# A change to a kernel

A Trainium2 kernel in raw Bass. Each change is traced through the code before it is run; then its result is given, and at the end why.

## The inputs

From the reference program:

~~~python
D_MODEL = 1024
BATCH = 1
SEQ = 1024
DEPTH = 1
DEC_BATCH = 8
DEC_SEQ = 8
PAST_LEN = 1024
PAGE_SIZE = 128
SB_HEADS = 8
SB_HEAD_DIM = 64
SB_WIDTH = SB_HEADS * SB_HEAD_DIM
Q_BLOCK = 128
SB_BIAS_INIT = -6.0
SSM_INNER = D_MODEL
SSM_HEAD_DIM = 64
SSM_HEADS = SSM_INNER // SSM_HEAD_DIM
SSM_GROUPS = 2
SSM_STATE = 128
CONV_WIDTH = 4
SSM_CHUNK = 128
CONV_DIM = SSM_INNER + 2 * SSM_GROUPS * SSM_STATE
PEER_HEADS = 8
PEER_KEYS = 128
PEER_EXPERTS = PEER_KEYS * PEER_KEYS
PEER_KEY_DIM = 256
PEER_TOPK = 16
PEER_TOKEN_BLOCK = 128
EPS = 1e-6
IN_SPLIT_SIZES = (SB_WIDTH, SB_WIDTH, SB_WIDTH, SSM_INNER, CONV_DIM, SSM_HEADS, D_MODEL, D_MODEL)
IN_PROJ_COLS = 3 * SB_WIDTH + SSM_INNER + CONV_DIM + SSM_HEADS + 2 * D_MODEL
kernel_name = 'hybrid_stickbreak_ssd_peer_decode_step'
~~~

The reference program's inputs, by name, type and shape:

~~~text
x_prompt: float32 [1, 1024, 1024]
x_sample: float32 [8, 8, 1024]
cache_k: float32 [1, 80, 128, 8, 64]
cache_v: float32 [1, 80, 128, 8, 64]
state_conv: float32 [1, 8, 3, 1536]
state_ssm: float32 [1, 8, 16, 64, 128]
page_table: int32 [8, 8]
c_prompt: float32 [1, 1024]
c_sample: float32 [8, 1024]
norm1_w: float32 [1, 1024]
norm2_w: float32 [1, 1024]
w_ada: float32 [1, 1024, 6144]
b_ada: float32 [1, 6144]
w_in: float32 [1, 1024, 6160]
sb_bias: float32 [1, 8]
conv_w: float32 [1, 4, 1536]
conv_b: float32 [1, 1536]
dt_bias: float32 [1, 16]
a_log: float32 [1, 16]
d_skip: float32 [1, 16]
ssm_norm_w: float32 [1, 1024]
w_br_attn: float32 [1, 512, 1024]
w_br_ssm: float32 [1, 1024, 1024]
w_out: float32 [1, 1024, 1024]
peer_w_query: float32 [1, 1024, 2048]
peer_keys1: float32 [1, 128, 128]
peer_keys2: float32 [1, 128, 128]
peer_u: float32 [1, 16384, 1024]
peer_v: float32 [1, 16384, 1024]
norm_f_w: float32 [1024]
~~~

## The kernel

This version passes the check below. Parts that the changes do not touch are left out, as marked.

~~~python
from contextlib import ExitStack, contextmanager
import numpy as np
import concourse.bass as bass
from concourse import mybir
ALU = mybir.AluOpType
ACT = mybir.ActivationFunctionType
AX = mybir.AxisListType
F32 = mybir.dt.float32
F16 = mybir.dt.float16
I32 = mybir.dt.int32
U32 = mybir.dt.uint32
P = 128
D = 1024
KC = D // P
SEQ = 1024
NSEQ = 8
LS = 8
# ... lines 18 to 21 left out
HEADS, HD = 8, 64
AW = HEADS * HD
SH, SP_ = 16, 64
# ... lines 25 to 34 left out
EH, TOPK, NK = 8, 16, 128
GRP = 4
NGRP = NK // GRP
TB = 32
TD = (TILES - 1) * P - TS
NTB = TD // TB
DSPLITS = ((0, TD // 2), (TD // 2, TD // 2))
ND = len(DSPLITS)
FULL = EH * TOPK
BLOCKS = 2
NROWS = BLOCKS * FULL
# ... lines 46 to 54 left out
V_STEPS = SWEPT
V_TAIL = 22
V_LATE = NK - V_STEPS - V_TAIL
# ... lines 58 to 60 left out
MOD_FIRST = 2 * KC
# ... lines 62 to 70 left out
    def __init__(self, eng, sem, passed=None):
        self.eng, self.sem, self.passed, self.base, self.n = eng, sem, passed, 0, 0
# ... lines 73 to 111 left out
def build(nc, a):
    with ExitStack() as top:
        taken = []
        def sem(name):
            taken.append(nc.alloc_semaphore(name=name))
            return taken[-1]
        def keep(name, shape, dt=F32):
            return top.enter_context(nc.sbuf_tensor(name, shape, dt))
# ... lines 120 to 133 left out
        with nc.sbuf_tensor("dt_tok", [P, TILES + 1, SH], F32) as s["dt_tok"]:
            with nc.sbuf_tensor("q", [HD, 2, SEQ], F32) as s["q"], nc.sbuf_tensor("k", [HD, 2, SEQ], F32) as s["k"], \
                    nc.sbuf_tensor("v_tok", [P, TILES + 1, AW], F32) as s["v_tok"]:
                with nc.sbuf_tensor("in_ring", [P, RING, KC, P], F32) as s["w_in"]:
                    s["w_in_loaded"] = [sem(f"w_in{u}") for u in range(RING)]
                    with nc.sbuf_tensor("x", [P, KC, T], F32) as s["x"]:
# ... lines 140 to 145 left out
            with nc.sbuf_tensor("y", [P, KC, T], F32) as s["y"]:
                ssd_phase(nc, a, s, sem)
                with nc.sbuf_tensor("x_again", [P, KC, T], F32) as s["x"]:
# ... lines 149 to 155 left out
        with nc.sbuf_tensor("u_chunks", [P, 4, KC, P], F32) as s["u"], \
                nc.sbuf_tensor("u_parts", [P, 2, 4, KC, P], F16) as s["u16"], \
                nc.sbuf_tensor("score_space", [P, 2 * 2 * EH * NK], F32) as s["scores"], \
                nc.sbuf_tensor("onehot_space", [P, 7 * SUB * NK], F16) as s["onehots"], \
                nc.sbuf_tensor("cand_space", [P, 2, EH, NCAND], F32) as s["cands"]:
            s["first"] = first_group(s)
            with nc.sbuf_tensor("h_parts", [P, 2, KC, T], F16) as s["h16"], \
                    nc.sbuf_tensor("row_top", [P, BLOCKS, 2 * EH, TOPK], F32) as s["row_top"], \
                    nc.sbuf_tensor("row_top_i", [P, BLOCKS, 2 * EH, TOPK], U32) as s["row_top_i"]:
# ... lines 165 to 181 left out
    def __init__(self, nc, sem, name, src, squares, s, psum, chunks=KC, rstd=None, splits=SPLITS):
# ... lines 183 to 206 left out
        def add(k, i):
            t0, n = self.splits[i]
            return pe.matmul(self.psum[:, i, 0:n], ones, self.sq[:, k, t0:t0 + n], start=(k == 0),
                             stop=(k == self.chunks - 1))
# ... lines 211 to 219 left out
    def vector(self, dve):
        for i, (t0, n) in enumerate(self.splits):
            dve.wait_ge(self.rooted, i + 1)
            r = self.rstd[:, t0:t0 + n]
            dve.reciprocal(r, r).then_inc(self.scaled, 1)
        dve.wait_ge(self.scaled, len(self.splits))
# ... lines 226 to 253 left out
    def __init__(self, nc, ctx, sem, name, tops, ring, spare=()):
        self.tops, self.ring = tops, ring
# ... lines 256 to 270 left out
    def vector(self, dve, turn, per, k, first=0):
        self.wait_loaded(dve, turn, per, k)
        dve.sem_inc(self.passed, 1)
        n = turn * per + (first + k)
        out = self.tops[:, n:n + 1] if isinstance(n, int) else self.tops[:, bass.ds(n, 1)]
        dve.tensor_reduce(out, self.buf[k % self.ring], AX.X, ALU.max, apply_absolute_value=True).then_inc(self.swept, 1)
class Turned:
    FILLS = 2
    def __init__(self, nc, ctx, sem, name, a, s, sweep, banks):
        self.a, self.s, self.sweep, self.banks = a, s, sweep, banks
        self.rows = ctx.enter_context(nc.sbuf_tensor(name + "_rows", [P, 2, D], F32))
# ... lines 282 to 288 left out
        at = k * self.FILLS + fill
# ... lines 290 to 298 left out
    def scalar(self, act, turn, per, k, fill, first=0):
        at, slot = k * self.FILLS + fill, k % 2
        if fill == 0:
            act.wait_ge(self.stored[slot], turn * (16 * per // 2) + 16 * (k // 2 + 1))
# ... lines 303 to 305 left out
        if fill == self.FILLS - 1:
# ... lines 307 to 310 left out
            act.dma_start(to, self.rows[:, slot, :]).then_inc(self.stored[slot], 16)
# ... lines 312 to 318 left out
class Scales:
    ROWS, N = 32, 3
# ... lines 321 to 369 left out
def ada_phase(nc, a, s, sem):
    N = 1 + NSEQ
    GROUP = 4
    GROUPS = MOD_FIRST // GROUP
    with ExitStack() as ctx:
        ring = ctx.enter_context(nc.sbuf_tensor("ada_ring", [P, MOD_FIRST, KC, P], F32))
        cond = ctx.enter_context(nc.sbuf_tensor("cond", [P, KC, N], F32))
        rows = ctx.enter_context(nc.sbuf_tensor("mod_rows", [N, MOD_FIRST, P], F32))
# ... lines 378 to 446 left out
def project_phase(nc, a, s, sem):
    TURNS = NCH // RING
    with ExitStack() as ctx:
        def sb(name, shape):
            return ctx.enter_context(nc.sbuf_tensor(name, shape, F32))
        ring, w_in = s["w_in"], s["w_in_loaded"]
# ... lines 453 to 494 left out
        v_sweep = Sweep(nc, ctx, sem, "proj_v", s["v_tops"], 4, sweep.buf)
        to_rows = Turned(nc, ctx, sem, "proj", a, s, sweep, [ps_v[:, :]])
        with nc.Block() as block:
# ... lines 498 to 507 left out
            def _(sp):
# ... lines 509 to 517 left out
                for u in range(2):
                    rows = slice(u * HD, (u + 1) * HD)
                    sp.dma_start(s["q"][:, u, :], a["proj"][0, rows, 0:SEQ]).then_inc(heads_in, 16)
                    sp.dma_start(s["k"][:, u, :], a["k_out"][0, rows, 0:SEQ]).then_inc(heads_in, 16)
# ... lines 522 to 667 left out
            def _(dve):
# ... lines 669 to 694 left out
                def convolve(c):
# ... lines 696 to 715 left out
                    dve.tensor_copy(out[:, 1:, :], raw_s[:, :, LS:LS + CW - 1]).then_inc(convolved, 1)
# ... lines 717 to 799 left out
def attend_phase(nc, a, s, sem):
    with ExitStack() as ctx:
        def sb(name, shape):
            return ctx.enter_context(nc.sbuf_tensor(name, shape, F32))
# ... lines 804 to 817 left out
        ROWS = 2 * LS
# ... lines 819 to 873 left out
        V_PASS = V_STEPS // (HEADS // 2)
        v_sweep = Sweep(nc, ctx, sem, "attend_v", s["v_tops"], 4)
# ... lines 876 to 884 left out
        with nc.Block() as block:
            @block.sync
            def _(sp):
# ... lines 888 to 895 left out
                def load(h, u):
                    row = h * HD if isinstance(h, int) else bass.ds(h * HD, HD)
                    rows = slice(row, row + HD) if isinstance(h, int) else row
                    sp.dma_start(q[:, u, :], q_rows[rows, 0:SEQ]).then_inc(qk_in[u], 16)
                    sp.dma_start(k[:, u, :], k_rows[rows, 0:SEQ]).then_inc(qk_in[u], 16)
# ... lines 901 to 957 left out
            def _(pe):
# ... lines 959 to 968 left out
                def past_scores(i, qs):
# ... lines 970 to 974 left out
                    for q in qs:
# ... lines 976 to 981 left out
                        rows = qz[:, i, q * P:(q + 1) * P]
# ... lines 983 to 1093 left out
            def _(dve):
# ... lines 1095 to 1101 left out
                def blocks():
# ... lines 1103 to 1113 left out
                    for g in range(2):
                        rows = slice(g * HD, (g + 1) * HD)
# ... lines 1116 to 1141 left out
                def sample(i, u, n):
# ... lines 1143 to 1150 left out
                    if step == at["soften"]:
# ... lines 1152 to 1155 left out
                        dve.tensor_copy(later_s[:, NPAGE - 1, :].rearrange("p (q g l) -> p g q l", g=2, l=LS),
                                        soft_new[:, heads, :].rearrange("p g (q l) -> p g q l", l=LS))
# ... lines 1158 to 1166 left out
                def head(i, u):
# ... lines 1168 to 1212 left out
                    for n in range(NSTEP):
# ... lines 1214 to 1219 left out
                        if u * NSTEP + n in V_SWEEP_AT:
                            v_sweep.vector(dve, i, V_PASS, V_SWEEP_AT[u * NSTEP + n])
# ... lines 1222 to 1228 left out
            def _(act):
# ... lines 1230 to 1250 left out
                def keep_values(i):
                    act.wait_ge(op_done, i * 2 + 2)
                    for e in range(2):
                        rows = slice(e * HD, e * HD + ROWS)
                        ins = act.copy(o_rows[rows, :, :], op[rows, :].rearrange("p (x d) -> p x d", d=P))
                    ins.then_inc(o_kept, 1)
                def take_past(i):
# ... lines 1258 to 1260 left out
                    for g in range(2):
                        rows = slice(g * HD, (g + 1) * HD)
                        to = o_s[rows, at, :].rearrange("p o (x e l) -> p (o x) e l", e=2, l=LS)
                        ins = act.copy(to, src[rows, :, :, g * LS:(g + 1) * LS])
# ... lines 1265 to 1285 left out
                def load_v(i, k):
                    g = i * (V_PASS // GRP) + k // GRP
                    src = a["v"][g, :, k % GRP, :] if isinstance(i, int) else a["v"][
                        bass.ds(g, 1), :, k % GRP, :].rearrange("o p d -> p (o d)")
                    v_sweep.load_turn(act, i, V_PASS, k, src)
                def head(i, u):
# ... lines 1292 to 1303 left out
                    def weigh(n):
                        _, _, off = STEPS[n]
                        act.wait_ge(weighted, base + n + 1)
                        if n >= 2:
                            act.wait_ge(pv_done, base + n - 1)
                        act.activation(wgt[:, n % 2, off:HALF], zs[:, n % 4, off:HALF], ACT.Exp,
                                       bias=bias).then_inc(w_ready, 1)
                    def take(half, after):
                        act.wait_ge(pv_done, base + after)
                        rows = slice(half * HD, (half + 1) * HD)
                        act.copy(out[rows, u, :], os_[rows, :]).then_inc(o_taken, 1)
                    log(0)
                    act.wait_ge(o_out[u], (i + 1) * 32)
                    for n in range(1, NSTEP):
                        log(n)
                        weigh(n - 1)
# ... lines 1320 to 1324 left out
                    weigh(NSTEP - 1)
# ... lines 1326 to 1335 left out
def ssd_phase(nc, a, s, sem):
    with ExitStack() as ctx:
        def sb(name, shape):
            return ctx.enter_context(nc.sbuf_tensor(name, shape, F32))
        def ps(name, cols):
            return ctx.enter_context(nc.psum_tensor(name, [P, cols], F32))
# ... lines 1342 to 1345 left out
        st = sb("st", [P, D])
# ... lines 1347 to 1350 left out
        xdt_ = sb("xdt", [P, 2, SH, SP_])
        xend_ = sb("xend", [P, 2, SH, SP_])
# ... lines 1353 to 1355 left out
        grow_ = sb("grow", [P, 2, SH, P])
# ... lines 1357 to 1366 left out
        grown, seg_exp, tail_in, y_done, st_done, taken = (
            sem("grown"), sem("seg_exp"), sem("tail_in"), sem("y_done"), sem("st_done"), sem("ssd_taken"))
# ... lines 1369 to 1380 stand in the diff
        HALF_RING = RING // 2
        mod_ps = acs_ps[0:1 + NSEQ, :]
# ... lines 1383 to 1386 left out
        h1 = sb("h1", [P, 2, D])
        def heads(t, g):
            return t[:, g * PER_G:(g + 1) * PER_G, :]
        with nc.Block() as block:
            @block.sync
            def _(sp):
# ... lines 1393 to 1406 left out
                for c in range(TILES + 1):
# ... lines 1408 to 1410 left out
                        sp.dma_start(ring[:, :, :, :],
                                     a["w_ada"][at:at + RING].rearrange("c p k m -> p c k m")).then_inc(ada_in, 16)
# ... lines 1413 to 1429 stand in the diff
            @block.tensor
            def _(pe):
# ... lines 1432 to 1460 left out
                def results(c, heads_):
# ... lines 1462 to 1467 left out
                    for h in heads_:
                        rows, k = (h % 2) * SP_, h // 2
                        out = y_ps[rows:rows + SP_, k * P:(k + 1) * P]
                        pe.matmul(out, xdt_[:, r, h, :], seg_[:, r, h, :], start=True, stop=False)
                        mm = pe.matmul(out, st[:, h * SP_:(h + 1) * SP_], grow_[:, r, h, :], start=False, stop=True)
# ... lines 1473 to 1527 left out
                xdt, seg, grow, xend, btok = (x[:, 0] for x in (xdt_, seg_, grow_, xend_, btok_))
                pe.wait_ge(tail_in, TILES + 1)
                for h in range(SH):
                    rows, c = (h % 2) * SP_, h // 2
# ... lines 1532 to 1542 stand in the diff
                    pe.wait_ge(own_b, q + 1)
                    if q:
                        pe.wait_ge(s_free, q)
# ... lines 1546 to 1577 left out
            def _(dve):
# ... lines 1579 to 1587 left out
                for rows, t in ((P, slice(0, TILES)), (TS, slice(TILES, TILES + 1))):
                    dt = s["dt_tok"][0:rows, t, :]
                    link.link(dve.tensor_tensor(dt, dt, dta[0:rows, t, :], ALU.max))
                    w = neg_a[0:rows, :].unsqueeze(1).to_broadcast([rows, t.stop - t.start, SH])
                    link.link(dve.scalar_tensor_tensor(dta[0:rows, t, :], dt, -1.0, w, ALU.mult, ALU.mult))
# ... lines 1593 to 1595 left out
                def start(c, n):
# ... lines 1597 to 1601 left out
                    for g in range(NG):
                        ins = dve.tensor_tensor(
                            heads(xdt_[:, r], g)[0:n],
                            xt_ps[0:n, g * 512:(g + 1) * 512].rearrange("p (h k) -> p h k", k=SP_),
                            s["dt_tok"][0:n, c, g * PER_G:(g + 1) * PER_G].unsqueeze(2).to_broadcast([n, PER_G, SP_]),
# ... lines 1607 to 1623 left out
                def scale(c, n):
                    r = c % 2
                    grow = grow_[:, r]
                    if n == P:
                        link.link(dve.tensor_copy(decay_[:, r, :], grow[:, :, P - 1]))
                    else:
                        own = grow[:, :, 0:n].rearrange("p h (q l) -> p h q l", l=LS)[:, :, :, LS - 1]
                        link.link(dve.tensor_copy(growth[:, :, :], own))
                    for g in range(NG):
                        ct = xc[:, c % 3, KC + NG + g, 0:n].unsqueeze(1).to_broadcast([P, PER_G, n])
                        x = heads(grow, g)[:, :, 0:n]
# ... lines 1635 to 1654 left out
                def prepare(c):
# ... lines 1656 to 1661 left out
                    dve.tensor_tensor(xend_[:, r, :, :], xdt_[:, r, :, :],
                                      end[:, :].unsqueeze(2).to_broadcast([P, SH, SP_]),
                                      ALU.mult).then_inc(tail_in, 1)
                def finish(c):
                    dve.wait_ge(y_done, c + 1)
                    st3 = st[:, :].rearrange("p (h k) -> p h k", k=SP_)
                    link.link(dve.tensor_tensor(st3, st3, decay_[:, c % 2, :].unsqueeze(2).to_broadcast([P, SH, SP_]),
# ... lines 1669 to 1681 left out
                xdt, seg, grow, xend, btok = (x[:, 0] for x in (xdt_, seg_, grow_, xend_, btok_))
# ... lines 1683 to 1690 left out
                last = seg[0:n, :, 0:n].rearrange("p h (q l) -> p h q l", l=LS)[:, :, :, LS - 1]
                pick = h1[0:n, 0, 0:SH * NSEQ].rearrange("p (h q) -> p h q", q=NSEQ)
# ... lines 1693 to 1696 left out
                dve.tensor_tensor(xend[0:n, :, :], xdt[0:n, :, :],
                                  end[0:n, :].unsqueeze(2).to_broadcast([n, SH, SP_]), ALU.mult).then_inc(tail_in, 1)
                for q in range(NSEQ):
                    slot = q % 2
                    if q >= 2:
                        dve.wait_ge(st_done, TILES + q - 1)
# ... lines 1703 to 1712 stand in the diff
                dve.wait_ge(y_done, TILES + 1)
                close(TILES, slice(SEQ, T), n)
                dve.wait_ge(taken, TILES + 3)
def add_gated(dve, link, dst, gate, src, src_sample, spare):
# ... lines 1717 to 1719 left out
    own = dst[:, SEQ:T].rearrange("p (q l) -> p q l", l=LS)
    g = gate[:, 1:].unsqueeze(2).to_broadcast([P, NSEQ, LS])
    link.link(dve.tensor_tensor(spare, src_sample.rearrange("p (q l) -> p q l", l=LS), g, ALU.mult))
    return dve.tensor_tensor(own, own, spare, ALU.add)
def merge_phase(nc, a, s, sem):
    with ExitStack() as ctx:
        def sb(name, shape):
            return ctx.enter_context(nc.sbuf_tensor(name, shape, F32))
# ... lines 1728 to 1733 left out
        spare = sb("spare", [P, 2, NSEQ, LS])
# ... lines 1735 to 1755 left out
        with nc.Block() as block:
# ... lines 1757 to 1764 left out
            def _(sp):
# ... lines 1766 to 1778 left out
                for u in range(2):
                    sp.wait_ge(br_taken, (KC - 2 + u + 1) * NS)
                    sp.dma_start(wb[:, u, :, :], a["w_out"][u]).then_inc(out_in[u], 16)
                with sp.Fori(1, KC // 2) as i:
                    for u in range(2):
                        sp.wait_ge(mix_done, (i - 1) * (2 * NS) + (u + 1) * NS)
                        sp.dma_start(wb[:, u, :, :], a["w_out"][i * 2 + u]).then_inc(out_in[u], 16)
# ... lines 1786 to 1789 left out
            def _(pe):
# ... lines 1791 to 1795 left out
                with pe.Fori(0, KC // 2) as i:
                    for u in range(2):
                        pe.wait_ge(br_in[u], (i + 1) * 64)
                        for j, (t0, n) in enumerate(SPLITS):
# ... lines 1800 to 1806 left out
                        for j, (t0, n) in enumerate(SPLITS):
# ... lines 1808 to 1816 left out
                with pe.Fori(0, KC // 2) as i:
                    for u in range(2):
                        pe.wait_ge(out_in[u], (i + 1) * 16)
                        pe.wait_ge(mix_taken, i * 2 + u + 1)
                        for j, (t0, n) in enumerate(SPLITS):
# ... lines 1822 to 1843 left out
            def _(dve):
# ... lines 1845 to 1858 left out
                with dve.Fori(0, KC // 2) as i:
                    for u in range(2):
                        dve.wait_ge(br_in[u], (i + 1) * 64)
                        for j, (t0, n) in enumerate(SPLITS):
# ... lines 1863 to 1872 left out
                with dve.Fori(0, KC // 2) as i, link.turns(i, KC // 2, 2):
                    for u in range(2):
# ... lines 1875 to 1879 left out
                        src = [(t0, ps[:, u * NS + j, 0:min(n, SEQ - t0)]) for j, (t0, n) in enumerate(SPLITS)]
# ... lines 1881 to 1887 left out
def query_phase(nc, a, s, sem):
    with ExitStack() as ctx:
        def sb(name, shape, dt=F32):
            return ctx.enter_context(nc.sbuf_tensor(name, shape, dt))
        K2, NT, RQ, WIDE = 2 * EH, TILES + 1, 4, 2
        keys = sb("keys", [P, 2, NK])
        wq = s["scores"][:, :].rearrange("p (c k e) -> p c k e", c=RQ, k=KC)
        wq16 = s["onehots"][:, 0:4 * D].rearrange("p (c x k e) -> p c x k e", c=2, x=2, k=KC)
        qh = s["onehots"][:, 4 * D:4 * D + 4 * T].bitcast(F32).rearrange("p (c t) -> p c t", c=2)
# ... lines 1897 to 1908 left out
        scales = Scales(nc, sb, sem, s, scale_ps)
        S_H, S_U, S_W = 0, 1, 2
# ... lines 1911 to 1918 stand in the diff
                for n in range(V_LATE):
                    at = NK - V_LATE + n
                    v_sweep.load(pool, n, a["v"][at // GRP, :, at % GRP, :])
            @block.sync
            def _(sp):
# ... lines 1924 to 1928 left out
                for c in range(K2):
                    if c + RQ < K2:
                        if c < WIDE:
                            sp.wait_ge(q_done, (c + 1) * NS)
                        else:
                            sp.wait_ge(wq_split, c - WIDE + 1)
# ... lines 1935 to 1938 left out
                for r in range(2):
                    sp.wait_ge(sc_out[r], 16 * K2 // 2)
            @block.tensor
            def _(pe):
                def queries(c, beside=None):
                    if c < WIDE:
                        pe.wait_ge(wq_in[c], 16)
                    else:
                        pe.wait_ge(h_split, KC)
                        pe.wait_ge(wq_split, c - WIDE + 1)
                    for q, (t0, n) in enumerate(SPLITS):
                        at = c * NS + q
                        pe.wait_ge(q_taken, at + 1)
                        for k in range(KC):
                            if c < WIDE:
# ... lines 1954 to 1961 left out
                def scores(c):
                    pe.wait_ge(q_taken, 4 + (c + 1) * NS)
                    for b, (t0, t1) in enumerate(BANK):
# ... lines 1965 to 1975 left out
                for c in range(2, K2):
                    queries(c, lambda: scores(c - 1))
                scores(K2 - 1)
            @block.scalar
            def _(act):
                def take(c):
                    if c >= 2:
                        act.wait_ge(sc_done, (c - 1) * 3)
                    for q, (t0, n) in enumerate(SPLITS):
                        at = c * NS + q
                        act.wait_ge(q_done, at + 1)
                        unit = units[:, Q_UNIT:Q_UNIT + 1] if c >= WIDE else 1.0
                        act.activation(qh[:, c % 2, t0:t0 + n], q_ps[:, at % 4, 0:n], ACT.Copy,
                                       scale=unit).then_inc(q_taken, 1)
                def lead_part(c):
                    act.wait_ge(wq_in[c % RQ], 16 * (c // RQ + 1))
                    if c >= WIDE + 2:
# ... lines 1993 to 2000 left out
                lead_part(WIDE)
                take(1)
                lead_part(WIDE + 1)
                for c in range(WIDE, K2):
                    take(c)
                    if c + 2 < K2:
                        lead_part(c + 2)
                    if c < WIDE + 2:
                        k = c - WIDE
# ... lines 2010 to 2013 left out
            def _(dve):
                link = Chain(dve, chain)
                def take(c):
                    if c >= 2:
                        dve.wait_ge(sc_out[c % 2], 16 * (c // 2))
                    for b, (t0, t1) in enumerate(BANK):
# ... lines 2020 to 2068 left out
                def rest_part(c):
                    dve.wait_ge(wq_hi, c - WIDE + 1)
# ... lines 2071 to 2077 left out
                rest_part(WIDE)
                take(0)
                rows_top(0)
                rest_part(WIDE + 1)
                for c in range(1, K2):
                    if WIDE < c < WIDE + 3:
                        k = c - WIDE - 1
                        dve.wait_ge(s["u_hi"], k + 1)
                        dve.scalar_tensor_tensor(u16[:, 1, k, :, :], u[:, k, :, :], units[:, U_SCALE:U_SCALE + 1],
                                                 u16[:, 0, k, :, :], ALU.mult, ALU.subtract).then_inc(s["u_split"], 1)
                    take(c)
# ... lines 2089 to 2096 stand in the diff
U_SCALE, DOT_UNIT, A_SCALE, A_UNIT, V_SCALE, V_UNIT, W_SCALE, Q_UNIT = range(8)
class Spot:
    def __init__(self, i, n):
        self.i, self.n = i, n
    def chunk(self, per=1, off=0, to=1):
        n = (self.n + off) // to * per
        return n if self.i is None else self.i * (TURN // to * per) + n
def dots_phase(nc, a, s, sem):
    with ExitStack() as ctx:
        def sb(name, shape, dt=F32):
            return ctx.enter_context(nc.sbuf_tensor(name, shape, dt))
        K2, HK = 2 * EH, EH * TOPK
        sc, rest_sc = (s["scores"][:, x * K2 * NK:(x + 1) * K2 * NK].rearrange("p (c n) -> p c n", n=NK)
                       for x in range(2))
        top_d = sb("top", [P, K2, TOPK])
        top_id = sb("top_i", [P, K2, TOPK], U32)
        top_f = sb("top_f", [P, K2, TOPK], F16)
# ... lines 2114 to 2118 left out
        hit = s["scores"][:, K2 * NK:].bitcast(F16).rearrange("p (e x j) -> p e x j", e=2, j=TOPK)
# ... lines 2120 to 2132 left out
        gl = sb("gelu", [P, 2, TD])
        RR = 4
        spare = sb("u_rows_in", [P, RR - 1, D])
        row = [s["rstd"][:, 0:D]] + [spare[:, r, :] for r in range(RR - 1)]
# ... lines 2137 to 2139 left out
        ps = ctx.enter_context(nc.psum_tensor("dot_ps", [P, ND, 512], F32))
        w_ps = ctx.enter_context(nc.psum_tensor("w_ps", [P, 4, 512], F32))
# ... lines 2142 to 2148 stand in the diff
        rows_kept, row_dotted, row_acted = sem("rows_kept"), sem("row_dotted"), sem("row_acted")
        tok_turned, tok_taken = sem("h_tok_turned"), sem("h_tok_taken")
# ... lines 2151 to 2158 left out
        EARLY = NTB - P // 2 // TB
# ... lines 2160 to 2181 left out
        def due(x, q):
            slot = x * ND + q
            return [n for n in range(WG) if 4 + n * 28 // WG == slot]
        def due_last(x, q):
            slot = x * ND + q
            return [n for n in range(WG // 2) if 2 + n * 7 // (WG // 2) == slot]
# ... lines 2188 to 2193 left out
        assert sum(ROWS_FIRST) + (DENSE - 1) * sum(ROWS_TURN) + sum(ROWS_TAIL) == NROWS, (
            sum(ROWS_FIRST), sum(ROWS_TURN), sum(ROWS_TAIL))
        with nc.Block() as block:
            @block.sync
            def _(sp):
# ... lines 2199 to 2223 left out
                for r in range(2):
                    sp.wait_ge(w_out[r], 16 * (EARLY // 2 + 1))
# ... lines 2226 to 2230 left out
                for r in range(2):
                    sp.wait_ge(g_out[r], 16 * GRP // 2)
                sp.dma_start(group["g"], a["g"][0:GRP].rearrange("e p t -> p e t")).then_inc(g_in, 16)
                for r in range(2):
                    sp.wait_ge(w_out[r], 16 * (NTB // 2 + 1))
                load_w(EARLY, NTB)
# ... lines 2237 to 2247 left out
            def _(pe):
# ... lines 2249 to 2275 left out
                def dots(at, beside=None):
                    pe.wait_ge(u_split, at.chunk(off=1))
                    for q, (t0, n) in enumerate(DSPLITS):
# ... lines 2279 to 2315 left out
            def _(act):
# ... lines 2317 to 2323 left out
                def gelu(at, beside=None):
                    r = at.n % 2
                    if at.i is not None or at.n >= 2:
                        act.wait_ge(g_out[r], at.chunk(16, 0, 2))
                    for q, (t0, n) in enumerate(DSPLITS):
# ... lines 2329 to 2334 left out
                    act.dma_start(a["g"][at.chunk()], gl[:, r, :]).then_inc(g_out[r], 16)
# ... lines 2336 to 2343 left out
                def weights(t, n):
                    r = (n // 8) % 2
                    if n % 8 == 0:
                        act.wait_ge(w_out[r], t * 32 + 16 * (n // 16 + 1))
# ... lines 2348 to 2352 left out
                    if n % 8 == 7:
                        act.wait_ge(w_taken, t * WG + (n + 1 + 4))
                        act.dma_start(a["w"][t * 4 + n // 8], w_stage[:, r, :, :]).then_inc(w_out[r], 16)
# ... lines 2356 to 2368 left out
                for r in range(2):
                    act.sem_inc(w_out[r], 16)
# ... lines 2371 to 2400 left out
                for x in range(TAIL):
# ... lines 2402 to 2417 left out
                    if x == TAIL - 2:
                        lead_v(1)
# ... lines 2420 to 2428 stand in the diff
                g = pick[:, 2, :].rearrange("p (h k) -> p h k", k=TOPK)
                chosen = top_f[:, :, :].rearrange("p (h e) k -> p h e k", e=2)
# ... lines 2431 to 2454 left out
                def select(t, piece):
# ... lines 2456 to 2458 left out
                    if piece == 0:
                        dve.wait_ge(sc_in, d * 16 + 16)
                        dve.sem_inc(passed, 1)
                        largest8(top, 0, sc, K2)
# ... lines 2463 to 2465 left out
                    if piece == 2:
                        places8(top_i, top, 0, sc, rest_sc, range(EH, K2))
                    if piece == 3:
# ... lines 2469 to 2471 left out
                        largest8(top, 8, rest_sc, K2)
                    if piece == 4:
                        apart()
                        places8(top_i, top, 8, rest_sc, None, range(K2))
# ... lines 2476 to 2492 left out
                    if piece == 10:
# ... lines 2494 to 2497 left out
                        for n, (by, op) in enumerate(((4, ALU.logical_shift_right), (15, ALU.bitwise_and),
# ... lines 2499 to 2583 left out
                rows = iter(range(NROWS))
                def dot_rows(n):
                    for _ in range(n):
                        dot_row(next(rows))
# ... lines 2588 to 2635 left out
                def rest_v(at, j):
                    dve.wait_ge(v_hi, at + 1)
                    dve.scalar_tensor_tensor(group["v_part"](1, j), group["v"][:, j, :],
                                             units[:, V_SCALE:V_SCALE + 1], group["v_part"](0, j), ALU.mult,
                                             ALU.subtract).then_inc(v_split, 1)
                def weigh(j):
                    if j == 0:
                        dve.wait_ge(g_in, 16)
                        dve.wait_ge(w_in, 32)
                    x = group["w"][:, :, j, :]
                    dve.tensor_tensor(x, x, by_block(group["g"][:, j, :]), ALU.mult).then_inc(weighed, 1)
                def rest_a(j):
                    dve.wait_ge(a_hi, j + 1)
                    dve.scalar_tensor_tensor(by_block(group["a"][:, 1, j, :]), group["w"][:, :, j, :],
# ... lines 2650 to 2659 stand in the diff
                dve.wait_ge(row_acted, 1)
                dve.tensor_tensor(s["row_coef"][:, :], row_dot[:, :], s["row_gate"][:, :], ALU.mult)
def sums_phase(nc, a, s, sem):
    with ExitStack() as ctx:
        def sb(name, shape, dt=F32):
            return ctx.enter_context(nc.sbuf_tensor(name, shape, dt))
        group = s["first"]
        w = [group["w"], sb("w_groups", [P, NTB, GRP, TB])]
        gl = group["g"]
        v = [group["v"], sb("v_group", [P, GRP, D])]
        v16_odd = sb("v_parts", [P, 2, GRP, D], F16)
# ... lines 2671 to 2674 left out
        spare = sb("rows_in", [P, RR - 1, D])
        row = [s["rstd"][:, 0:D]] + [spare[:, r, :] for r in range(RR - 1)]
# ... lines 2677 to 2729 left out
        with nc.Block() as block:
            @block.sync
            def _(sp):
# ... lines 2733 to 2737 left out
                                 a["w"][:, :, cols, :].rearrange("b p e t -> p b (e t)")).then_inc(w_in[r], 16)
                def load_g(g):
# ... lines 2740 to 2745 stand in the diff
                    for k in range(KC):
                        if k == 0:
# ... lines 2748 to 2772 left out
            def _(pe):
# ... lines 2774 to 2784 left out
                def total(g, r, i):
                    pe.wait_ge(v_split, g * GRP + GRP)
                    pe.wait_ge(a_split, g * GRP + GRP)
                    for m in range(KC):
                        for q, (t0, n) in enumerate(DSPLITS):
# ... lines 2790 to 2812 left out
                for k in (0, *range(DVE_ADDS + 1, KC)):
# ... lines 2814 to 2817 left out
                    for q, (t0, n) in enumerate(DSPLITS):
# ... lines 2819 to 2823 left out
            def _(act):
# ... lines 2825 to 2837 left out
                        lead_a(g, r, j)
                def turn(g, r, i):
                    if not isinstance(g, int) or g < LAST:
# ... lines 2841 to 2846 stand in the diff
                    x = back_ps.rearrange("p (k t) -> p k t", t=P)
                    k = slice(b % 2 * 4, (b % 2 + 1) * 4)
                    act.copy(big[b // 2][:, k, :], x).then_inc(back_taken, 1)
# ... lines 2850 to 2870 left out
            def _(dve):
                link = Chain(dve, chain)
                def weigh(g, r, i, js):
                    for j in js:
                        if j == 0:
                            dve.wait_ge(w_in[r], i * 16 + 16)
                            dve.wait_ge(g_in, g * 16)
                        x = w[r][:, :, j, :]
                        dve.tensor_tensor(x, x, flat(gl[:, j, :]), ALU.mult).then_inc(weighed, 1)
                def rest_v(g, r, js):
                    for j in js:
                        dve.wait_ge(v_hi, g * GRP + j + 1)
                        dve.scalar_tensor_tensor(v_part(r, 1, j), v[r][:, j, :], units[:, V_SCALE:V_SCALE + 1],
                                                 v_part(r, 0, j), ALU.mult, ALU.subtract).then_inc(v_split, 1)
                def rest_a(g, r, js):
                    for j in js:
                        dve.wait_ge(a_hi, g * GRP + j + 1)
                        dve.scalar_tensor_tensor(flat(a16[r][:, 1, j, :]), w[r][:, :, j, :],
                                                 units[:, A_SCALE:A_SCALE + 1], flat(a16[r][:, 0, j, :]),
                                                 ALU.mult, ALU.subtract).then_inc(a_split, 1)
                def add(g, m):
                    for q, (t0, n) in enumerate(DSPLITS):
                        at = m * ND + q
                        if held(at) and g < LAST:
                            continue
                        dve.wait_ge(sum_done, (g + 1) * PER + at + 1)
                        x = acc[:, m, t0:t0 + n]
                        if g == 0 or held(at):
                            ins = dve.tensor_scalar(x, ps[:, bank(at), 0:n], sum_unit[:, :], None, ALU.mult)
                        else:
                            ins = dve.scalar_tensor_tensor(x, ps[:, bank(at), 0:n], sum_unit[:, :], x, ALU.mult,
                                                           ALU.add)
                        ins.then_inc(held_taken if held(at) else sum_taken, 1)
                def add_row(n):
                    dve.wait_ge(row_in[n % RR], 16 * (n // RR + 1))
                    dve.wait_ge(row_added, n + 1)
# ... lines 2907 to 2917 stand in the diff
                        if more:
                            if m < 2:
                                weigh(n, o, k, (2 * m, 2 * m + 1))
                            elif m < 4:
                                rest_v(n, o, (2 * m - 4, 2 * m - 3))
                            elif m < 6:
                                rest_a(n, o, (2 * m - 8, 2 * m - 7))
# ... lines 2925 to 2939 left out
                def gated_rows():
                    dve.wait_ge(back_taken, BACKS)
                    own = acc[:, :, SEQ:T].rearrange("p k (q l) -> p k q l", l=LS)
                    gate = s["mod"][:, 5 * KC:6 * KC, 1:].unsqueeze(3).to_broadcast([P, KC, NSEQ, LS])
# ... lines 2944 to 2969 left out
                for k in range(KC):
                    x = acc[:, k, :]
                    dve.scalar_tensor_tensor(x, x, s["par"][:, W_NF + k:W_NF + k + 1], s["rstd"][:, :], ALU.mult,
# ... lines 2973 to 2978 stand in the diff
                    pool.indirect_dma_start(
                        row[n % RR], None, a["v"].rearrange("g p j d -> (g p j) d"),
# ... lines 2981 to 2984 left out
                for i, n in enumerate((4, 2)):
# ... lines 2986 to 2989 left out
OUTS = {
    "y_out": (P, KC, T), "k_out": (4, P, T), "v_out": (T, AW), "conv_out": (P, 12, 1 + NSEQ, CW - 1),
    "ssm_out": (1 + NSEQ, NST, D),
# ... lines 2993 to 3000 left out
def laid_out(i):
    x = np.concatenate([i["x_prompt"][0], i["x_sample"].reshape(TS, D)])
    c = np.concatenate([i["c_prompt"], i["c_sample"]])
    w = i["w_in"][0]
    ends = np.cumsum([0, AW, AW, AW, D, CONV, SH, D, D])
    q, k, v, z, xbc, dt, ga, gs = (w[:, ends[n]:ends[n + 1]] for n in range(8))
    par = np.concatenate([
        channels(i["norm1_w"][0]), channels(i["norm2_w"][0]), channels(i["norm_f_w"]),
        channels(i["ssm_norm_w"][0]), channels(np.repeat(i["d_skip"][0], SP_)), channels(i["b_ada"][0]),
# ... lines 3010 to 3013 left out
    return {
# ... lines 3015 to 3023 left out
        "state_ssm": i["state_ssm"][0].reshape(NSEQ, D, NST).transpose(0, 2, 1),
# ... lines 3025 to 3029 left out
        "w_out": chunked(i["w_out"][0]),
# ... lines 3031 to 3033 left out
        "v": i["peer_v"][0].reshape(NK, NGRP, GRP, D).transpose(1, 0, 2, 3),
    }
SCRATCH = {"proj": (NCH, P, T), "o": (AW, T), "x_mid": (P, KC, T), "w": (NTB, P, NK, TB)}
def kernel(**inputs):
# ... lines 3038 to 3050 left out
    y = r["y_out"].transpose(2, 1, 0).reshape(T, D)
# ... lines 3052 to 3054 left out
    ssm = r["ssm_out"].transpose(0, 2, 1).reshape(1 + NSEQ, SH, SP_, NST)
    return (
        y[None, :SEQ], y[SEQ:].reshape(NSEQ, LS, D),
        k[:SEQ].reshape(1, 1, SEQ, HEADS, HD), v[:SEQ].reshape(1, 1, SEQ, HEADS, HD),
        conv[None, :1], ssm[None, :1],
        k[SEQ:].reshape(1, NSEQ, LS, HEADS, HD), v[SEQ:].reshape(1, NSEQ, LS, HEADS, HD),
        conv[None, 1:], ssm[None, 1:],
    )
~~~

## The check

Each version is built for the chip and then run in the instruction-level simulator with its race detector on. The run must end, and the outputs must be finite and agree with the reference within bounds. A version can fail by a data race, a semaphore race, a deadlock, NaN or inf, wrong values, a read of memory that it has not written, or a refusal by the build. The simulator fills memory that was never written with NaN and refuses most reads of bytes that still belong to an earlier tile.

## Change 1, to the kernel above

~~~diff
--- before.py
+++ after.py
@@ -1369,12 +1369,12 @@
         b_ready, acs_done, dta_ready = sem("b_ready"), sem("acs_done"), sem("dta_ready")
         dt_act = sem("dt_act")
         chain = sem("ssd_chain")
-        h0_in, st_out = [sem(f"h0_in{u}") for u in range(2)], [sem(f"st_out{u}") for u in range(2)]
+        h0_in, st_out = [sem(f"h0_in{u}") for u in range(3)], [sem(f"st_out{u}") for u in range(2)]
         last_out = sem("last_out")
         own_b, s_free = sem("own_b"), sem("s_free")
         const, par = s["const"], s["par"]
         ident = const[:, C_ID:C_ID + P]
-        h0 = sb("h0", [P, 2, D])
+        h0 = sb("h0", [P, 3, D])
         bseq = sb("bseq", [P, 2, NG, NST])
         growth = sb("growth", [P, SH, NSEQ])
         ring = sb("ada_rest", [P, RING, KC, P])
@@ -1413,17 +1413,17 @@
                     if c + 2 <= TILES:
                         load_x(c + 2)
                     load_z(c)
+                def load_state(q):
+                    sp.dma_start(h0[:, q % 3, :], a["state_ssm"][q]).then_inc(h0_in[q % 3], 16)
+                for q in range(3):
+                    load_state(q)
                 sp.wait_ge(taken, TILES + 2)
                 sp.dma_start(a["ssm_out"][0], st[:, :]).then_inc(last_out, 16)
                 for q in range(NSEQ):
-                    if q >= 2:
-                        sp.wait_ge(s_free, q - 1)
-                    sp.dma_start(h0[:, q % 2, :], a["state_ssm"][q]).then_inc(h0_in[q % 2], 16)
-                    if q >= 1:
-                        sp.wait_ge(s_free, q)
-                        sp.dma_start(a["ssm_out"][q], h1[:, (q - 1) % 2, :]).then_inc(st_out[(q - 1) % 2], 16)
-                sp.wait_ge(s_free, NSEQ)
-                sp.dma_start(a["ssm_out"][NSEQ], h1[:, (NSEQ - 1) % 2, :]).then_inc(st_out[(NSEQ - 1) % 2], 16)
+                    sp.wait_ge(s_free, q + 1)
+                    if q + 3 < NSEQ:
+                        load_state(q + 3)
+                    sp.dma_start(a["ssm_out"][q + 1], h1[:, q % 2, :]).then_inc(st_out[q % 2], 16)
                 for u in range(2):
                     sp.wait_ge(st_out[u], 16 * (NSEQ // 2))
                 sp.wait_ge(last_out, 16)
@@ -1532,11 +1532,11 @@
                     pe.matmul(y_ps[rows:rows + SP_, c * P:c * P + n], xdt[0:n, h, :], seg[0:n, h, 0:n],
                               start=(c % 4 == 0), stop=True, skip_group_check=True)
                 for q in range(NSEQ):
-                    pe.wait_ge(h0_in[q % 2], 16 * (q // 2 + 1))
+                    pe.wait_ge(h0_in[q % 3], 16 * (q // 3 + 1))
                     for h in range(SH):
                         rows, c = (h % 2) * SP_, h // 2
                         mm = pe.matmul(y_ps[rows:rows + SP_, c * P + q * LS:c * P + (q + 1) * LS],
-                                       h0[:, q % 2, h * SP_:(h + 1) * SP_], grow[:, h, q * LS:(q + 1) * LS],
+                                       h0[:, q % 3, h * SP_:(h + 1) * SP_], grow[:, h, q * LS:(q + 1) * LS],
                                        start=False, stop=True, skip_group_check=True)
                     if q == NSEQ - 1:
                         mm.then_inc(y_done, 1)
@@ -1703,10 +1703,10 @@
                         dve.wait_ge(st_out[slot], 16 * (q // 2))
                     dve.tensor_scalar(bseq[0:n, slot, :, :], btok[0:n, :, :], mask[:, q:q + 1], None,
                                       ALU.mult).then_inc(own_b, 1)
-                    dve.wait_ge(h0_in[slot], 16 * (q // 2 + 1))
+                    dve.wait_ge(h0_in[q % 3], 16 * (q // 3 + 1))
                     link.link(dve.tensor_tensor(
                         h1[:, slot, :].rearrange("p (h k) -> p h k", k=SP_),
-                        h0[:, slot, :].rearrange("p (h k) -> p h k", k=SP_),
+                        h0[:, q % 3, :].rearrange("p (h k) -> p h k", k=SP_),
                         growth[:, :, q].unsqueeze(2).to_broadcast([P, SH, SP_]), ALU.mult))
                     dve.wait_ge(st_done, TILES + q + 1)
                     dve.tensor_tensor(h1[:, slot, :], h1[:, slot, :], st_ps[:, 0:1024], ALU.add).then_inc(s_free, 1)
@@ -1911,8 +1911,8 @@
         h, h16, u, u16, units = s["h"], s["h16"], s["u"], s["u16"], s["units"]
         BANK = ((0, 4), (4, 8), (8, 9))
         v_sweep = Sweep(nc, ctx, sem, "query_v", s["v_tops"], 2)
-        V_PASS = V_LATE // (K2 - WIDE)
-        assert V_LATE == V_PASS * (K2 - WIDE)
+        V_FROM, V_STEPS_Q = 2, 11
+        V_AT = [V_LATE * c // V_STEPS_Q for c in range(V_STEPS_Q + 1)]
         with nc.Block() as block:
             @block.gpsimd
             def _(pool):
@@ -2089,8 +2089,9 @@
                     if WIDE + 2 <= c + 3 < K2:
                         rest_part(c + 3)
                     rows_top(c)
-                    for k in range(V_PASS if WIDE <= c + 1 < K2 else 0):
-                        v_sweep.vector(dve, 0, 2, (c + 1 - WIDE) * V_PASS + k, NK - V_LATE)
+                    if V_FROM <= c < V_FROM + V_STEPS_Q:
+                        for k in range(V_AT[c - V_FROM], V_AT[c - V_FROM + 1]):
+                            v_sweep.vector(dve, 0, 2, k, NK - V_LATE)
 GATE_UP = 4096.0
 LOW = -3.0e38
 A_BITS = 28
@@ -2142,7 +2143,7 @@
         pick_ps = ctx.enter_context(nc.psum_tensor("pick_ps", [P, 512], F32))
         side_ps = ctx.enter_context(nc.psum_tensor("side_ps", [P, 512], F32))
         dot_done, gelu_done = sem("dot_done"), sem("gelu_done")
-        g_out = [sem(f"g_out{r}") for r in range(2)]
+        g_out = s["g_out"] = [sem(f"g_out{r}") for r in range(2)]
         w_out = [sem(f"w_out{r}") for r in range(2)]
         sc_in, tile_read = sem("sc_in"), sem("tile_read")
         row_in = [sem(f"u_row_in{r}") for r in range(RR)]
@@ -2420,9 +2421,6 @@
                         lead_v(GRP - 1)
                         act.wait_ge(row_dotted, NROWS)
                         act.activation(row_dot[:, :], row_dot[:, :], ACT.Gelu_apprx_tanh).then_inc(row_acted, 1)
-                for r in range(2):
-                    act.wait_ge(g_out[r], 16 * NK // 2)
-                    act.wait_ge(w_out[r], 16 * (NTB // 2 + 1))
             @block.vector
             def _(dve):
                 link = Chain(dve, chain)
@@ -2650,10 +2648,10 @@
                                              units[:, A_SCALE:A_SCALE + 1], by_block(group["a"][:, 0, j, :]), ALU.mult,
                                              ALU.subtract).then_inc(a_split, 1)
                 rest_v(0, 0)
+                for j in range(GRP):
+                    weigh(j)
                 rest_v(1, 1)
                 rest_v(2, GRP - 1)
-                for j in range(GRP):
-                    weigh(j)
                 rest_v(3, 2)
                 for j in range(GRP):
                     rest_a(j)
@@ -2740,6 +2738,8 @@
                     cols = slice(g * GRP, (g + 1) * GRP) if isinstance(g, int) else bass.ds(g * GRP, GRP)
                     sp.dma_start(gl[:, :, :], a["g"][cols, :, :].rearrange("e p t -> p e t")).then_inc(g_in, 16)
                 sp.sem_inc(w_in[0], 16)
+                for r in range(2):
+                    sp.wait_ge(s["g_out"][r], 16 * NK // 2)
                 load_w(1, 1)
                 load_v(1, 1)
                 def load_x():
@@ -2841,6 +2841,8 @@
                         parts(g + 1, 1 - r, i + r)
                 act.sem_inc(v_hi, GRP)
                 act.sem_inc(a_hi, GRP)
+                for r in range(2):
+                    act.wait_ge(s["g_out"][r], 16 * NK // 2)
                 rounds(act, turn)
                 def take_back(b):
                     act.wait_ge(back_done, b + 1)
@@ -2907,11 +2909,25 @@
                     to, x = big[n // FULL], row[n % RR].rearrange("p (k d) -> p k d", d=P)
                     dve.scalar_tensor_tensor(to, x, s["row_coef"][:, n:n + 1], to, ALU.mult,
                                              ALU.add).then_inc(row_added, 1)
+                def first_turn(m, rows, n, o, k):
+                    for at, x in enumerate(rows):
+                        if 2 + at * (KC - 2) // len(rows) == m:
+                            add_row(x)
+                    if m == KC // 2:
+                        weigh(n, o, k, range(GRP))
+                    if m == KC // 2 + 1:
+                        rest_v(n, o, range(GRP))
+                    if m == KC // 2 + 2:
+                        rest_a(n, o, range(GRP))
                 def turn(g, r, i):
                     more = g < LAST
                     n, o, k = g + 1, 1 - r, i + r
                     rows = range(NROWS * g // WORKED, NROWS * (g + 1) // WORKED) if g < WORKED else ()
                     for m in range(KC):
+                        if g == 0:
+                            add(g, m)
+                            first_turn(m, rows, n, o, k)
+                            continue
                         for at, x in enumerate(rows):
                             if at * KC // len(rows) == m:
                                 add_row(x)
@@ -2973,6 +2989,8 @@
                                              ALU.mult).then_inc(y_ready, 1)
             @block.gpsimd
             def _(pool):
+                for r in range(2):
+                    pool.wait_ge(s["g_out"][r], 16 * NK // 2)
                 def fetch_row(n):
                     if n >= RR:
                         pool.wait_ge(row_added, n - RR + 1 + 1)
~~~

### Trace

1. Hunks in order.
 - ssd declarations: `h0_in` goes from 2 to 3 semaphores and `h0` from `[P, 2, D]` to `[P, 3, D]`, +4096 bytes per partition.
 - ssd sync: three state loads move ahead of the `taken` wait, and the loop now follows `s_free`.
 - ssd tensor and vector: slot `q % 3`, target `16 * (q // 3 + 1)`.
 - query: the late sweep is spread over 11 steps through `V_AT`.
 - dots: `g_out` is published in `s`, the closing ACT waits on `g_out` and `w_out` go, and `weigh` moves ahead of `rest_v(1, 1)`.
 - sums: `g_out` waits on SP, ACT and Pool, and a special `g == 0` turn on DVE.

2. State loads. `load_state(0..2)` fill slots 0, 1, 2. Trip q=0 waits `s_free` 1, loads state 3 into slot 0 and stores `h1[:, 0]`. Trip q=4 waits 5, loads state 7 into slot 1 and stores `h1[:, 0]`. Trips 5 to 7 load nothing. Slots receive 3, 3 and 2 loads. The last waits are q=6 on `h0_in[0]` for 48 and q=7 on `h0_in[1]` for 48, and both slots do get three loads (0,3,6 and 1,4,7).

3. Can load 3 overwrite slot 0 while it is being read? DVE reads it in the product into `h1`. The later add carries `s_free`, after the linked product and after `dve.wait_ge(st_done, TILES + q + 1)`. PE reads `h0[:, q % 3]` before the matmuls that raise `st_done`, and the Trainium skill's TensorE page says matmuls start and complete in program order. So `s_free >= q + 1` covers both readers. Both have also passed their `h0_in` wait before the next load on that semaphore, so one load at a time is in flight per semaphore.

4. `h1` slots. For q=2 DVE waits `st_out[0] >= 16`, the store of q=0; for q=7, `st_out[1] >= 48`, the stores of q=1, 3, 5. The closing waits ask for 64 on each, and each gets four stores. Does SP lock up? At q=0 it needs DVE's first add, which needs state 0 (already issued), `own_b` and PE. DVE at q=2 needs the store of q=0, issued after `s_free` 1. No cycle appears. The early loads write only `h0`, whose printed users are these; the phase's full allocation list is left out, so the 4 KiB cannot be totalled.

5. Query sweep. `V_LATE` is `128 - SWEPT - 22`; `SWEPT` is left out. The old assertion required divisibility by 14; with SWEPT = 64 it is 42. Then `V_AT` is 0,3,7,11,15,19,22,26,30,34,38,42. At c=2, k runs 0..2, at c=7 22..25, at c=12 38..41. Whatever the value, the first bound is 0 and the last is `V_LATE`, so each k occurs once and in order. Columns `NK - V_LATE + k` and ring slot `k % 2` match the Pool loads in n order. c reaches 15 in the loop, so all 11 steps run. Pool does nothing before its loads, so a shifted DVE schedule only delays or advances a slot's release.

6. Removed ACT waits: which accesses lose their order? The `w` stores are still awaited in dots by SP, `sp.wait_ge(w_out[r], 16 * (NTB // 2 + 1))`, just before `load_w(EARLY, NTB)`. With NTB = 26 that is 224, and `act.sem_inc(w_out[r], 16)` plus 13 stores gives 16 + 208 = 224. So `w_stage` and the DRAM `w` remain covered when the block ends.

7. `g_out` is different. Each `gelu` waits for the earlier store of its slot, so at the end of dots at most chunks 126 and 127 may still be reading `gl`, an SBUF buffer released with dots. Sixty-four stores per slot give 1024 = `16 * NK // 2`, the value the three new waits ask for. DRAM side: `load_g` on SP reads `a["g"]` after SP's wait. No sums engine increments `g_out` in the printed lines, and the full count is the landed value.

8. SBUF side: who writes possibly recycled bytes in sums? SP writes `w[1]` and `v[1]` through `load_w(1, 1)` and `load_v(1, 1)`, after its wait. ACT writes the odd parts inside `rounds`, after its wait. Pool's wait is its first statement, so gathered rows into `spare` are covered. DVE has no direct wait. Its `weigh` follows `w_in[1]`, raised by an SP load issued after the wait; `rest_v` and `rest_a` follow `v_hi` and `a_hi` from ACT; `add_row` follows Pool's `row_in` for its row.

9. An exception is `add(0, m)` up to m=2, before the first `add_row`. It waits only on PE's `sum_done`; PE's printed waits are `v_split` and `a_split`, with group 0 split already in dots. So the writes to `acc` by `add(0, 0)` to `add(0, 2)` are not ordered with the last two `g` stores by any printed line. Is `acc` in released bytes? Its allocation is left out. It spans `SEQ:T` on `KC` chunks, the shape of a full `[P, KC, T]` tensor. If it sits in storage outside dots, or away from `gl`, nothing collides. The start of the accumulated `big` is likewise left out. This remains the open risk and cannot be made a fault from printed lines.

10. Earlier `weigh` in dots. It needs `g_in` 16 and `w_in` 32, raised by SP loads that depend on `g_out` and `w_out`, not on `rest_v(1..3)` in the printed lines. `rest_v(1, 1)` still waits `v_hi >= 2`. `rest_a` still comes after `weigh` and `a_hi`. Data are unchanged, only the order.

11. First sums turn, KC = 8: `add(0, 0)`, `add(0, 1)`, then rows from m=2 via `2 + at * 6 // len(rows)`, which stays in 2..7, so every row is added once in order. At m=4 come four `weigh`, at 5 four `rest_v`, at 6 four `rest_a`: the same 12 operations as before. Could PE and DVE block each other? `total(0)` needs the adds, done at each m before the waits on group 1. `weigh(1)` needs SP loads, `rest_v` ACT, `rest_a` ACT after `weighed`; none of those printed needs a later `add(0, m)`. `continue` skips the rest of the body; its tail is left out, but `add` itself is called.

12. Weighing. The state ring is closed by `s_free` after `st_done`, the sweep keeps each k once, and the first turn keeps its operations. The riskiest access is a write into storage recycled from `gl` while stores 126 and 127 read it; `sp.wait_ge(s["g_out"][r], 16 * NK // 2)` and its ACT and Pool twins close the printed writers, with `acc` unproven. The forecast is a pass, a data race on `acc` being the chief alternative.

Verdict before the run: it passes the check (chance of passing: 74 in 100).

### Result

The version passed the check. It also gave the right result on a Trainium2 chip.

## Why change 1 passed

A near version failed with a data race:

~~~text
RaceCondition: Single-core race (core 0)
WRITE(rows_in) without proper synchronization with prior op READ(gelu) that updates g_out1 to 1024, but this WRITE only waited on g_out1 >= 1008 since its last clear or decrement (106 increments before that are not counted). Both are SDMA packets (numbered per (queue, engine) ring, over the whole run, in the order their producers registered them): prior is packets on HWDGE queue of Activation (qActDynamicHW) engines 0,1,2,3,4,5,6,7,8,9,10,11,12,13,14,15 (#405 on engine 0); current is packets on SWDGE queue 0 (qPoolDynamic) engines 0,1,2,3,4,5,6,7,8,9,10,11,12,13,14,15 (#753 on engine 0): diffe [cut]
[cut]
~~~

From that version to this one:

~~~diff
--- before.py
+++ after.py
@@ -2842,4 +2842,6 @@
                 act.sem_inc(v_hi, GRP)
                 act.sem_inc(a_hi, GRP)
+                for r in range(2):
+                    act.wait_ge(s["g_out"][r], 16 * NK // 2)
                 rounds(act, turn)
                 def take_back(b):
@@ -2988,4 +2990,6 @@
             @block.gpsimd
             def _(pool):
+                for r in range(2):
+                    pool.wait_ge(s["g_out"][r], 16 * NK // 2)
                 def fetch_row(n):
                     if n >= RR:
~~~

The easiest place to break was the reuse of dots storage by `rows_in`. The change removes ACT's closing `act.wait_ge(g_out[r], 16 * NK // 2)` from dots, so the last stores out of `gl` (tensor `gelu`) can still be reading when sums begins. Before the change, that wait finished inside the dots block.

`gelu` itself waits only for the previous store of its slot. Before chunk 127 the wait is 16 × 63 = 1008 on `g_out[1]`, and its own store brings the count to 16 × 64 = 1024.

The near version's message gives exactly these numbers. WRITE(`rows_in`), a Pool indirect gather on the SWDGE queue, "only waited on g_out1 >= 1008", while READ(`gelu`) on Activation's queue updates it to 1024.

The differing line that closes the named pair is `pool.wait_ge(s["g_out"][r], 16 * NK // 2)`, placed before `fetch_row`. The Trainium skill's DMA page gives the rule: data has landed only at the full completion increment, and a queue does not order separate DMAs. Publishing `g_out` through `s` lets sums wait on the same semaphores. Whether the near version would corrupt data on a chip is not run.

The trace in hindsight. The forecast was right, and step 8 decided it: Pool's wait is "its first statement", so gathered rows are covered; step 7's 1024 and the two open chunks agree with the message's 1008 and 1024. Step 5 is false in one place: "at c=7 22..25". There `V_AT[5]` is 19 and `V_AT[6]` is 22, so k runs 19..21; 22..25 belongs to c=8. The rest of that list recounts correctly for the supposed SWEPT = 64, a guess at a left-out value. Step 9 rested on the left-out allocation of `acc`; the passing run showed no race there, and the chip's result was right. Step 4's space total was also left out; the build accepted it.

To carry over. When a closing wait on a DMA store moves from one phase into the next, check that each engine which writes the released SBUF bytes, Pool gathers included, is ordered after the full final count rather than the count the last producer waited for.
